# A change to a kernel

A Trainium2 kernel in raw Bass. Each change is traced through the code before it is run; then its result is given, and at the end why.

## The inputs

From the reference program:

~~~python
D_MODEL = 1024
BATCH = 1
SEQ = 512
DEPTH = 2
HEAD_DIM = 64
MLA_HEADS = 6
MLA_NOPE = 64
MLA_ROPE = 32
MLA_V = 64
MLA_Q_LORA = 256
MLA_KV_LORA = 128
NSA_HEADS = 6
NSA_KV_HEADS = 2
NSA_GROUP = NSA_HEADS // NSA_KV_HEADS
NSA_BRANCHES = 3
CMP_LEN = 32
CMP_STRIDE = 16
CMP_HIDDEN = 128
SEL_LEN = 64
SEL_TOPK = 16
WINDOW = 512
SB_HEADS = 4
D_MIX = MLA_HEADS * MLA_V + NSA_HEADS * HEAD_DIM + SB_HEADS * HEAD_DIM
D_FF = 2816
ROPE_THETA = 500000.0
PARTIAL_ROT = HEAD_DIM // 4
Q_BLOCK = 128
EPS = 1e-6
NEG_INF = -1e30
FORCE_SCORE = 1e4
NSA_KV_W = NSA_KV_HEADS * HEAD_DIM
IN_WIDTHS = (MLA_Q_LORA, MLA_KV_LORA, MLA_ROPE,
             NSA_HEADS * HEAD_DIM,
             NSA_KV_W, NSA_KV_W, NSA_KV_W, NSA_KV_W, NSA_KV_W, NSA_KV_W,
             NSA_HEADS * NSA_BRANCHES,
             SB_HEADS * HEAD_DIM, SB_HEADS * HEAD_DIM, SB_HEADS * HEAD_DIM)
D_IN = sum(IN_WIDTHS)
DEPTH_2 = 1
CHUNK = 128
GM_GROUPS = 8
GM_GROUP_DIM = 64
WINDOW_2 = 128
Q_HEADS = 8
def setup_inputs(seed=0):
    out = dict(first_inputs(seed))
    for name, value in second_inputs(seed + 1).items():
        if name != "x":
            out[name + "_2"] = value
    return out
def setup_inputs(seed=0):
    import zlib
    import numpy as np
    out = dict(_drawn_inputs(seed))
    spreads = {}
    factors = {'mla_q_norm': 5.514,
     'mla_kv_norm': 4.479,
     'nsa_gate_bias': 4.326,
     'nsa_cmp_pos_k': 8.0,
     'ffn2_norm': 2.926,
     'attn_norm_g_2': 3.288,
     'gm_v_norm_g_2': 6.896,
     'gm_b_spatial_2': 6.128,
     'attn_sinks_2': 61.112,
     'ffn_norm_g_2': 2.679,
     'router_group_b_2': 3.308,
     'router_expert_b_2': 32.913}
    for name, (base, spread) in spreads.items():
        noise = np.random.default_rng([zlib.crc32(name.encode()), seed]).standard_normal(out[name].shape)
        drawn = base * np.exp(spread * noise) if base else spread * noise
        out[name] = __import__('jax').numpy.asarray(drawn.astype(out[name].dtype))
    for name, factor in factors.items():
        out[name] = (out[name] * factor).astype(out[name].dtype)
    return out
~~~

## The kernel

This version passes the check below. Parts that the changes do not touch are left out, as marked.

~~~python
from contextlib import ExitStack
import numpy as np
import concourse.bass as bass
from concourse import mybir
ALU = mybir.AluOpType
ACT = mybir.ActivationFunctionType
AX = mybir.AxisListType
F32 = mybir.dt.float32
F32R = mybir.dt.float32r
P = 128
S = 512
D = 1024
KC = D // P
TB = S // P
# ... lines 15 to 18 left out
FS = 256
GC = 0.7978845608028654
HD = 64
C_CQ, C_CKV, C_KR, C_NQ, C_KC, C_VC, C_KS, C_VS, C_KW, C_VW, C_G, C_SQ, C_SK, C_SV, C_END = (
    int(v) for v in np.cumsum([0, 256, 128, 32, 384, 128, 128, 128, 128, 128, 128, 18, 256, 256, 256]))
_CONST = {}
# ... lines 25 to 87 left out
MIX = (
# ... lines 89 to 96 left out
    + [("uq", 0, 12, "act"), ("kn", 0, 13, "act"), ("uq", 1, 12, "act"), ("rope", 0, None, "dve")]
    + [j for h in range(1, 5) for j in (("kn", h, 13, "act"), ("uq", h + 1, 12, "act"), ("rope", h, None, "dve"))]
    + [("kn", 5, 13, "act"), ("mv", 0, 13, "act"), ("rope", 5, None, "dve"), ("mv", 1, 13, "act")]
# ... lines 100 to 106 stand in the diff
           ("sb", 3), ("p", 7)] + [("q", c) for c in range(KC)]
OUT_T = {j: T_LIN + len(HEADS) + i for i, j in enumerate(OUT_SEQ)}
T_MIX = T_LIN + len(HEADS) + len(OUT_SEQ)
# ... lines 110 to 113 left out
NHD = len(HEADS)
TLF = TL - NHD
N_SPLIT = 10
LAST_TICKET = {}
# ... lines 118 to 124 stand in the diff
GELU_IN_AT = {("rope", 9): 1, ("rope", 0): 0}
GELU_AT = {("sv", 1): 1, ("uq", 2): 0}
GELU_OUT_AT = {("rope", 12): 1, ("rope", 2): 0}
LAST_TICKET[10] = TICKET["xs_k", 0]
LAST_TICKET[11] = TICKET["rope", 12]
P_LOAD, Q_LOAD = (14, 15, 16, 18), 17
# ... lines 131 to 135 left out
SLOT_DMAS = [2 * NSL + sum(MIX_DMAS[s::3]) for s in range(3)]
SB_PLACE = {0: (0, 0), 1: (1, P), 2: (2, 0), 3: (1, 0)}
UNITS = []
for _kind, _h in HEADS:
    for _i in range(TB):
        br = ["mla"] if _kind == "mla" else ["cmp", "sel", "win"]
        for _b in br:
# ... lines 143 to 149 stand in the diff
def run_slices(eng, n, up_step, down_step):
    up_step(0, 0)
    with eng.Fori(0, (n - 1) // 2) as i:
# ... lines 153 to 157 left out
def build(nc, a, out):
    with ExitStack() as ctx:
        def sb(name, shape):
            return ctx.enter_context(nc.sbuf_tensor(name, shape, F32))
        def sem(name):
            return ctx.enter_context(nc.semaphore(name))
        const = sb("const", [P, _CN])
        def cst(name, rows=P, lo=0, hi=None):
            c0, c1 = _CONST[name]
            return const[0:rows, c0 + lo:(c1 if hi is None else c0 + hi)]
        ident = cst("ident")
# ... lines 169 to 186 left out
        place_of["probs"] = nc.sbuf_base
        probs = sb("probs", [P, 3, S])
        probs_T = sb("probs_T", [P, 2, S])
# ... lines 190 to 192 left out
        cmp_w2 = sb("cmp_w2", [P, 2, HD])
        hid_cmp = sb("hid_cmp", [P, 2, 62])
        cmp_t = sb("cmp_t", [P, 4, 62])
        bias_c = sb("bias_c", [P, 2])
# ... lines 197 to 203 stand in the diff
        rel = sb("rel", [32, 8])
        bs = sb("bs", [8, P])
        rw = sb("rw", [P, KC, 20])
        rb = sb("rb", [P, 20])
        lg = sb("lg", [P, TB, 20])
        rx = sb("rx", [P, 14, TB, 16])
# ... lines 210 to 223 left out
        def view(*dims):
            n = int(np.prod(dims))
            v = arena[:, off[0]:off[0] + n]
            off[0] += n
            if len(dims) == 2:
                v = v.rearrange("p (a b) -> p a b", b=dims[1])
            return v
        q6 = view(6, S)
        k6 = view(6, S)
        mv = view(TB, 384)
        nq = view(3, S)
        nk = view(4, S)
        vsw = view(2 * TB, P)
        vs, vw = (vsw.rearrange("p (b t) d -> p b t d", t=2)[:, :, t, :] for t in range(2))
        sq_T = view(2, S)
        sk_T = view(2, S)
        sv = view(TB, 256)
        pairs, pos_at, cmp_in = [], [], []
        for _ in range(2):
            first = off[0]
            pairs.append(view(2, S))
            pos_at.append(view(16, 2)[:, :, 0])
            cmp_in.append(first)
        assert cmp_in[1] + 2 * S + 31 + 16 * 30 < 18000
# ... lines 248 to 254 stand in the diff
        sig_b = arena[:, 0:KC * S].rearrange("p (a b) -> p a b", b=S)
        bias_t = view(8, 256)
        gv = view(S)
        ab_at = off[0]
        ab_T = view(8, S)
# ... lines 260 to 262 left out
        ws_n = probs_T[:, :, :].rearrange("p a (b c) -> p (a b) c", c=P)
        rrow = rx[0:8, :, :, :].rearrange("p a b c -> p (a b c)")[:, 0:384]
        gelu_t = [probs[:, c, :] for c in range(2)]
# ... lines 266 to 326 left out
        acc = [ctx.enter_context(nc.psum_tensor(f"acc{i}", [P, S], F32)) for i in range(2)]
        score = [ctx.enter_context(nc.psum_tensor(f"score{i}", [P, S], F32)) for i in range(4)]
        turn = [ctx.enter_context(nc.psum_tensor(f"turn{i}", [P, S], F32)) for i in range(2)]
# ... lines 330 to 344 left out
        w_loaded = [sem(f"w_loaded{s}") for s in range(3)]
        small_loaded = sem("small_loaded")
        acc_full = sem("acc_full")
# ... lines 348 to 386 left out
        pt_ready = sem("pt_ready")
# ... lines 388 to 407 left out
        rel_stored = sem("rel_stored")
        bias_loaded = sem("bias_loaded")
# ... lines 410 to 415 stand in the diff
        ab_split = sem("ab_split")
        merged_hi_ready = sem("merged_hi_ready")
# ... lines 418 to 474 left out
        def dmajor(name, p=P):
            return a[name].rearrange("l (c p) f -> l p c f", p=p)
        w_gate = [dmajor("ffn1_w_gate"), dmajor("ffn2_w_gate")]
        w_up = [dmajor("ffn1_w_up"), dmajor("ffn2_w_up")]
        w_down = [dmajor("ffn1_w_down"), dmajor("ffn2_w_down")]
        w_in, w_out = dmajor("w_in"), dmajor("w_out")
        w_uq, w_ukv = dmajor("mla_w_uq"), dmajor("mla_w_ukv")
        x_tok = a["x"].rearrange("a (b p) d -> p (a b) d", p=P)
# ... lines 483 to 489 stand in the diff
        X_ROWS = {"g": 4, "u": 4, "d": 2}
        def s3(s, c, n):
            return slot[s][:, 0:c * n].rearrange("p (c n) -> p c n", n=n)
        SECOND = ([("u", 0), ("u", 256), ("q", 0), ("v", 0), ("v", 256), ("q", 256), ("kv", 0)]
# ... lines 494 to 500 stand in the diff
                 + [("q", c, 2) for c in range(2)] + [("v", b, 3 + b // 2) for b in range(4)]
                 + [("q", c, 5) for c in range(2, 4)] + [("k", 0, 6), ("vtok", 0, 6)]
# ... lines 503 to 505 left out
                 + [("pa", c, 15 + c // 4) for c in range(8)]
                 + [("pb", c, 17 + c // 4) for c in range(8)]
# ... lines 508 to 511 left out
        T2 = {(n, i): j for j, (n, i, _) in enumerate(SEC_T)}
        LAST2 = {ld: j for j, (_, _, ld) in enumerate(SEC_T) if ld is not None}
# ... lines 514 to 516 left out
        def _(sp):
# ... lines 518 to 554 left out
            def ffn(l, ph):
                def load(s, sl, ap):
# ... lines 557 to 560 left out
                    sp.dma_start(s3(s, KC, FS) if s < 2 else s3(2, 2, D), ap).then_inc(w_loaded[s], 16)
# ... lines 562 to 569 left out
            def mix_loads(l):
                wi = w_in[l]
                def cols(s, c0, n, at_=0, w=256):
                    sp.dma_start(s3(s, KC, w)[:, :, at_:at_ + n], wi[:, :, c0:c0 + n]).then_inc(w_loaded[s], 16)
                for n in range(NLM):
# ... lines 575 to 616 left out
                    elif n == 12:
                        sp.dma_start(s3(s, 2, 576), w_uq[l]).then_inc(w_loaded[s], 16)
                    elif n == 13:
                        sp.dma_start(s3(s, 1, 768), w_ukv[l]).then_inc(w_loaded[s], 16)
                    elif n < 12:
                        w1 = a["nsa_cmp_w1_k" if n == 11 else "nsa_cmp_w1_v"][l].rearrange("(c q d) j -> q d c j", q=2, d=HD)
                        for q in range(2):
# ... lines 624 to 630 stand in the diff
                ffn(l, 0)
                mix_loads(l)
                ffn(l, 1)
# ... lines 634 to 636 left out
            for n, (name, c0) in enumerate(SECOND):
# ... lines 638 to 645 left out
                if name == "q":
                    for c in range(2):
                        for g in range(2):
# ... lines 649 to 657 stand in the diff
                    first = {"u": 0, "v": 512, "kv": 1536, "gate": 1792}[name]
                    sp.dma_start(s3(s, KC, 256), w_in2[:, :, first + c0:first + c0 + 256]
                                 ).then_inc(w_loaded[s], 16)
            sp.wait_ge(acc_full, full_at(L, 0, T2["wo", KC - 1] + 1))
# ... lines 662 to 705 left out
        L = DEPTH
        OUT_HEADS = [("mla", h) for h in range(6)] + [("nsa", h) for h in range(6)]
        ROPES = ([(q6[0:96, h, :], "mla", ("uq", h)) for h in range(6)]
# ... lines 709 to 723 left out
        for i in range(6):
            EVAC["uq", i] = (q6[0:96, i, :], 96.0 ** -0.5)
            EVAC["kn", i] = (k6[0:HD, i, :], 1.0)
        for i in range(TB):
            EVAC["mv", i] = (mv[:, i, :], 1.0)
        def taken(eng, l, base, n):
            eng.wait_ge(acc_free[n % 2], free_at(l, base, n + 2))
        def unit_info(n):
            kind, h, i, br, first, last = UNITS[n]
            blk = slice(i * P, (i + 1) * P)
# ... lines 734 to 764 stand in the diff
        @block.tensor
        def _(pe):
            mm = nc.tensor.matmul
            def acc_wait(l, base, n):
                pe.wait_ge(acc_free[n % 2], free_at(l, base, n))
                return acc[n % 2]
            def slot_wait(s, l, n_dmas):
                pe.wait_ge(w_loaded[s], at(l, 16 * SLOT_DMAS[s], 16 * n_dmas))
            def window_bias():
                pe.wait_ge(const_loaded, 16)
                pe.wait_ge(params_loaded, N_PARAMS)
                mm(turn[1][0:8, 0:384], rel[:, :], cst("bucket_rows", rows=32), start=True, stop=True
                   ).then_inc(rel_full, 1)
            def sum_squares(k, sq, n_direct):
# ... lines 779 to 782 left out
                mm(turn[0][:, :], cst("ones"), sums, start=False, stop=True).then_inc(ssq_full, 1)
            def slices(l, ph):
                base, gub = (B1, B2)[ph], ph * 2 * NSL
                def half(sl, w):
# ... lines 787 to 792 left out
                    hi, lo = [t[:, :].rearrange("p (c n) -> p c n", n=FS) for t in (w_hi[w], w_lo[w])]
# ... lines 794 to 815 left out
                def down(sl, par, last):
# ... lines 817 to 819 left out
                    hi, lo = [t[:, :].rearrange("p (c n) -> p c n", n=D) for t in (w_hi[tile], w_lo[tile])]
# ... lines 821 to 856 left out
            def by_token(ps, s, width, col, n, blocks, n_k=KC, src=h_T):
                for j, b in enumerate(blocks):
                    for kc in range(n_k):
                        m = mm(ps[:, j * n:(j + 1) * n], src[:, kc, b * P:(b + 1) * P],
                               s3(s, n_k, width)[:, kc, col:col + n], start=kc == 0, stop=kc == n_k - 1)
                return m
            def attend(l, per, u0, n_units, info, s_done, fr, fbase, head0):
                def scores(n):
                    u = info(n)
                    if n >= 4:
                        pe.wait_ge(s_done, at(l, per, u0 + n - 3))
                    mm(score[n % 4][:, 0:u["w"]], u["q"], u["k"], start=True, stop=True).then_inc(s_full, 1)
                def turns(n):
                    u = info(n)
# ... lines 871 to 890 stand in the diff
                AHEAD = 3
                for n in range(min(AHEAD, n_units)):
# ... lines 893 to 900 left out
            def mix(l):
                def compress(kv, j0, j1):
                    name, ld = (("xs_k", 11), ("xs_v", 10))[kv]
                    if j0 == 0:
                        slot_wait(ld % 3, l, NSL + sum(MIX_DMAS[ld % 3:ld + 1:3]))
# ... lines 906 to 915 left out
                for n, (name, i, ld, who) in enumerate(MIX):
                    if ld is not None and ld < N_SPLIT:
                        pe.wait_ge(mix_w_split, at(l, N_SPLIT, ld + 1))
                    elif ld is not None:
                        s = ld % 3
                        slot_wait(s, l, NSL + sum(MIX_DMAS[s:ld + 1:3]))
# ... lines 922 to 929 left out
                    if (name, i) == ("kc", 0):
# ... lines 931 to 934 left out
                        mm(turn[1][:, :], cst("ones"), probs[:, 2, :], start=True, stop=True).then_inc(lssq_full, 1)
# ... lines 936 to 974 left out
                    elif name == "rope":
                        t, kind, _ = ROPES[i]
# ... lines 977 to 1026 left out
                def out_first(c):
# ... lines 1028 to 1033 left out
                    for kc in range(6):
                        cols = slice(kc * 256 + (c % 2) * P, kc * 256 + (c % 2) * P + P)
                        hi, lo = out_hi[j % 2][:, cols], out_lo[P_LOAD[j] % 3][:, cols]
# ... lines 1037 to 1065 left out
                slot_wait(ld % 3, l, NSL + sum(MIX_DMAS[ld % 3:ld + 1:3]))
# ... lines 1067 to 1109 left out
            def chunk_of(ps, ld, width, col, hi, lo, kcs, n_k, ready=None, sem_=h_split):
# ... lines 1111 to 1125 left out
            def linear2(n, name, i, ld, kcs=range(KC), ready=None):
                ps = acc_wait(L, 0, n) if kcs[0] == 0 else acc[n % 2]
                pe.wait_ge(sec_split, ld + 1)
                hi, lo = (h_hi, h_lo) if name == "u" else mix_h
# ... lines 1130 to 1145 left out
            def sliding_and_gates():
                u0 = L * NU
                def scores(n):
# ... lines 1149 to 1151 left out
                    mm(score[n % 2][:, 0:u["w"]], u["q"], u["k"], start=True, stop=True).then_inc(s_full, 1)
                def turns(n):
                    u = swa_info(n)
                    pe.wait_ge(p_ready, u0 + n + 1)
                    if n >= 2:
                        pe.wait_ge(pt_ready, u0 + n - 1)
                    for j in range(len(u["v"])):
                        m = nc.tensor.transpose(turn[n % 2][:, j * P:(j + 1) * P],
                                                probs[:, n % 3, j * P:(j + 1) * P], ident)
                    m.then_inc(t_full, 1)
                def values(n):
                    u = swa_info(n)
                    t = u["head"]
                    if u["begin"] and t >= 2:
# ... lines 1166 to 1176 stand in the diff
                scores(0)
                scores(1)
                half_gate(0)
# ... lines 1180 to 1192 left out
            for n, (name, i, ld) in enumerate(SEC_T):
# ... lines 1194 to 1199 left out
                if name in ("u", "q", "k"):
                    linear2(n, name, i, ld, ready={("u", 0): 3 * KC * L, ("q", 0): 3 * KC * L + KC}.get((name, i)))
                    if (name, i) == ("u", 0):
# ... lines 1203 to 1205 left out
                        mm(turn[1][:, :], cst("ones"), o_T[:, KC - 1, :], start=False, stop=True).then_inc(ssq_full, 1)
                    if (name, i) == ("u", 3):
                        pe.wait_ge(summed, 3 * L + 2)
                        mm(turn[0][:, :], cst("ones"), gated2[0], start=True, stop=True).then_inc(ssq_full, 1)
# ... lines 1210 to 1233 left out
                elif name in ("pa", "pb"):
                    c0 = 0 if name == "pa" else 4
                    if i == 0:
                        pe.wait_ge(ab_split, c0 + 4)
# ... lines 1238 to 1242 left out
                elif name == "route":
                    for kc in range(KC):
                        if kc == 2:
# ... lines 1246 to 1248 left out
                            mm(turn[0][:, :], cst("ones"), route_sq[KC - 1], start=False, stop=True).then_inc(ssq_full, 1)
# ... lines 1250 to 1255 left out
                elif name == "rank":
                    every = member[:, :, :].rearrange("p b e -> p (b e)")
                    mm(score[3][:, 64:128], cst("ones"), every, start=True, stop=True).then_inc(counts_full, 1)
# ... lines 1259 to 1274 left out
            def gate_or_up(t, bank, n, q):
                for j in range(2):
                    pe.wait_ge(x_lo_ready[t], n * 2 + j + 1)
                    hi, lo = (w[t][j][:, :].rearrange("p (c f) -> p c f", f=XF) for w in (x_hi, x_lo))
# ... lines 1279 to 1289 left out
            def down_x(n, extra=None):
                pe.wait_ge(xhid_split, n + 1)
                pe.wait_ge(yslot_ready, n + 1)
                for j in range(2):
# ... lines 1294 to 1298 left out
                    hi, lo = (w[t][j][:, :].rearrange("p (c d) -> p c d", d=D) for w in (x_hi, x_lo))
# ... lines 1300 to 1350 left out
        def _(act):
            fn = nc.scalar.activation
            def split_weights(l, ph, w, sl, tile=None):
                tile = w if tile is None else tile
                dmas = ph * (NSL + sum(MIX_DMAS[w::3]))
                act.wait_ge(w_loaded[w], at(l, 16 * SLOT_DMAS[w], 16 * dmas + sl * 16 + 16))
                fn(w_hi[tile][:, :], slot[w][:, :], ACT.Copy).then_inc(w_hi_ready[w], 1)
            def split_mix(l, n):
                dmas = NSL + sum(MIX_DMAS[n % 3:n + 1:3])
                act.wait_ge(w_loaded[n % 3], at(l, 16 * SLOT_DMAS[n % 3], 16 * dmas))
# ... lines 1361 to 1363 left out
                fn(mix_w[n % 2][0][:, 0:w], slot[n % 3][:, 0:w], ACT.Copy).then_inc(mix_w_hi_ready, 1)
            def split_second(n):
                s = n % 3
                act.wait_ge(w_loaded[s], 16 * (L * SLOT_DMAS[s] + sum(SEC_DMAS[s:n + 1:3])))
                if n >= 3:
                    act.wait_ge(acc_full, full_at(L, 0, LAST2[n - 2] + 1))
                fn(sec_hi(n)[:, :], slot[s][:, :], ACT.Copy).then_inc(sec_hi_ready, 1)
            def norm_both():
                k = 3 * L
                split_second(0)
                for c in range(KC):
                    act.wait_ge(x_final, k * KC + c + 1)
                    fn(h_hi[:, c, :], x_T[:, c, :], ACT.Copy, scale=g_both[:, 1, c:c + 1]).then_inc(h_hi_ready, 1)
                    fn(h_T[:, c, :], x_T[:, c, :], ACT.Square).then_inc(squared, 1)
                act.drain()
                for c in range(KC):
                    fn(o_T[:, c, :], h_T[:, c, :], ACT.Copy, scale=g_both[:, 0, c:c + 1]).then_inc(squared, 1)
# ... lines 1381 to 1384 left out
                fn(rt[:, :], rt[:, :], ACT.Exp, scale=-0.5).then_inc(rstd_ready, 1)
                split_second(2)
                for c in range(KC):
                    act.wait_ge(h_ready, c + 1)
                    fn(mix_h[0][:, c, :], h_T[:, c, :], ACT.Copy).then_inc(h_hi_ready, 1)
                split_second(3)
            def row_scale(k):
# ... lines 1392 to 1394 left out
                fn(rstd[:, :], rstd[:, :], ACT.Exp, scale=-0.5).then_inc(rstd_ready, 1)
# ... lines 1396 to 1408 left out
            def slices(l, ph):
                gub, fb = ph * 2 * NSL, (F1, F2)[ph]
                def step(sl):
# ... lines 1412 to 1424 left out
                    for c in range(2):
                        fn(et[:, c, :], gated[c], ACT.Tanh, scale=0.5).then_inc(sig_ready, 1)
# ... lines 1427 to 1432 left out
            def attend(l, per, u0, n_units, info, fr, fbase, head0, dest, sink):
                def exps(n):
                    u = info(n)
# ... lines 1436 to 1439 left out
                    src = probs[:, n % 3, 0:w] if sink else score[st][:, 0:w]
                    m = fn(probs[:, n % 3, 0:w], src, ACT.Exp, bias=stats[:, 0, st:st + 1],
                           accum_out=stats[:, 1, st:st + 1])
                    if sink:
                        m = fn(stats[:, 3, st:st + 1], sinks[:, u["h"]:u["h"] + 1], ACT.Exp,
# ... lines 1445 to 1456 stand in the diff
                        t, c = head0 + u["head"], u["head"] // 2
                        act.wait_ge(pv_done, at(l, per, u0 + n + 1))
                        fn(dest[u["out"], c, :], acc[t % 2][u["out"], :], ACT.Copy
                           ).then_inc(acc_free[t % 2], 1)
                        if u["head"] % 2 == 1:
                            act.drain()
                            fn(o_hi[:, c, :], dest[:, c, :], ACT.Copy).then_inc(o_hi_ready, 1)
# ... lines 1464 to 1472 left out
            def mix(l):
                split_mix(l, 1)
                row_scale(l * 3 + 1)
                for n, (name, i, ld, who) in enumerate(MIX):
                    if who == "act":
                        act.wait_ge(acc_full, mix_full(l, n + 1))
                        if name == "cmp":
# ... lines 1480 to 1486 stand in the diff
                                cols = slice(j * 256, (j + 1) * 256)
                                m = fn(t[:, cols], acc[n % 2][:, cols], ACT.Copy, scale=rstd_T[:, 2 * i + j:2 * i + j + 1])
                        else:
                            t, sc = EVAC[name, i]
                            m = fn(t, acc[n % 2][0:t.shape[0], 0:t.shape[1]], ACT.Copy, scale=sc)
# ... lines 1492 to 1494 left out
                    if (name, i) in GELU_AT:
                        act.wait_ge(gelu_pre, at(l, 2, 2 - GELU_AT[name, i]))
                        fn(cmp_t[:, 2, :], cmp_t[:, 1, :], ACT.Tanh, scale=GC).then_inc(gelu_exp, 1)
# ... lines 1498 to 1502 left out
                    if (name, i) == ("ckv", 0):
                        taken(act, l, BM, n)
                        fn(probs[:, :, :], lora[:, 0:3, :], ACT.Square).then_inc(lsq_ready, 1)
                    if (name, i) == ("ks", 0):
# ... lines 1507 to 1510 left out
                        fn(et[:, :, :], et[:, :, :], ACT.Exp, scale=-0.5).then_inc(lrstd_ready, 1)
                    if name == "gate":
                        taken(act, l, BM, n)
                        fn(gates_e[:, :, :], gates[:, :, :], ACT.Exp, scale=-1.0).then_inc(gate_exp, 1)
                attend(l, NU, 0, NU, unit_info, l, BM, T_LIN, o_T, False)
                def split_out(j):
                    ld = P_LOAD[j]
                    act.wait_ge(w_loaded[ld % 3], at(l, 16 * SLOT_DMAS[ld % 3], 16 * (NSL + sum(MIX_DMAS[ld % 3:ld + 1:3]))))
                    if j >= 2:
                        act.wait_ge(acc_full, mix_full(l, OUT_T["p", 2 * j - 3] + 1))
                    fn(out_hi[j % 2][:, :], slot[ld % 3][:, 0:1536], ACT.Copy).then_inc(out_hi_ready, 1)
# ... lines 1522 to 1540 left out
                def sb_out(h):
# ... lines 1542 to 1544 left out
                    fn(o_T[r, 6 + h // 2, :], acc[t % 2][r, :], ACT.Copy).then_inc(acc_free[t % 2], 1)
# ... lines 1546 to 1582 left out
            def gelu_tanh(j):
                act.wait_ge(gelu_pre, 2 * L + j + 1)
                fn(gelu_t[j % 2][:, :], gelu_t[j % 2][:, :], ACT.Tanh, scale=2 * GC).then_inc(gelu_exp, 1)
            def sliding_and_gates():
# ... lines 1587 to 1595 left out
                def evac_turn(n):
# ... lines 1597 to 1600 left out
                    fn(probs_T[:, n % 2, 0:w], turn[n % 2][:, 0:w], ACT.Copy).then_inc(pt_ready, 1)
# ... lines 1602 to 1620 left out
                for n in range(NSW):
# ... lines 1622 to 1626 left out
                    if n == SV_STEP:
                        for c in range(4):
                            act.wait_ge(ab_ready, 4)
                            fn(ab_hi[c], ab_T[:, c, :], ACT.Copy).then_inc(ab_hi_ready, 1)
# ... lines 1631 to 1634 left out
                for c in range(4, 8):
                    fn(ab_hi[c], ab_T[:, c, :], ACT.Copy).then_inc(ab_hi_ready, 1)
            TANH_AT = {("q", 0): (0,), ("q", 1): (1,), ("v", 0): (2,), ("v", 1): (3,), ("v", 2): (4, 5), ("v", 3): (6, 7)}
            for n, (name, i, ld) in enumerate(SEC_T):
                if (name, i) == ("gate", 0):
                    sliding_and_gates()
                if name in ("v", "q", "k", "vtok"):
                    act.wait_ge(acc_full, full_at(L, 0, n + 1))
                    ps = acc[n % 2][:, :]
                    if name == "v":
                        b, hf = i % 2, i // 2
                        m = fn(vtok[:, 2 * b:2 * b + 2, hf * 256:(hf + 1) * 256],
                               ps.rearrange("p (a b) -> p a b", b=256), ACT.Copy, scale=0.5)
# ... lines 1648 to 1654 stand in the diff
                if ld is not None and name != "gate" and LAST2[ld] == n and 3 < ld + 2 < NSEC:
                    split_second(ld + 2)
                for j in TANH_AT.get((name, i), ()):
                    gelu_tanh(j)
                if name == "k":
                    act.wait_ge(ssq_full, 3 * L + 2)
                    fn(rstd[:, :], turn[0][:, :], ACT.Ln, scale=1.0 / D, bias=eps[:, :])
                    act.wait_ge(ln_pre, 1)
                    fn(lnst[:, 2, :], lnst[:, 1, :], ACT.Ln, scale=1.0 / 512, bias=eps[:, :])
                    act.drain()
                    fn(rstd[:, :], rstd[:, :], ACT.Exp, scale=-0.5).then_inc(rstd_ready, 1)
                    fn(lnst[:, 3, :], lnst[:, 2, :], ACT.Exp, scale=-0.5).then_inc(ln_rstd, 1)
                if name == "pb":
                    act.wait_ge(merged_ready, i + 1)
                    fn(merged_hi[:, i, :], sig_a[:, i, :], ACT.Copy).then_inc(merged_hi_ready, 1)
                if name == "route":
                    k = 3 * L + 2
                    for c in range(KC):
                        act.wait_ge(x_final, k * KC + c + 1)
                        fn(route_sq[c], x_T[:, c, :], ACT.Square).then_inc(squared, 1)
                        fn(h_T[:, c, :], x_T[:, c, :], ACT.Copy, scale=gains[:, k, c:c + 1]).then_inc(h_ready, 1)
# ... lines 1676 to 1680 left out
                    for j in range(2 * TB):
                        act.wait_ge(htok_full, j + 1)
                        fn(h_tok[:, j // 2, (j % 2) * S:(j % 2 + 1) * S], turn[j % 2][:, :], ACT.Copy,
                           scale=rstd_T[:, j // 2:j // 2 + 1]).then_inc(htok_ready, 1)
# ... lines 1685 to 1688 left out
            def split_x(t, n):
                for j in range(2):
                    act.wait_ge(x_loaded_w[t][j], n * 16 + 16)
                    fn(x_hi[t][j][:, :], x_raw[t][j], ACT.Copy).then_inc(x_hi_ready[t], 1)
# ... lines 1693 to 1697 left out
            def hidden_out(n):
                act.wait_ge(xhid_turned, n + 1)
                fn(xhid_hi[:, :, :], turn[0][:, :].rearrange("p (c t) -> p c t", t=P), ACT.Copy).then_inc(xhid_hi_ready, 1)
# ... lines 1701 to 1707 left out
            def step(n, q, first=False, last=None, fresh=False):
# ... lines 1709 to 1713 left out
                fn(sig, score[q][:, :], ACT.Tanh, scale=0.5).then_inc(xsig_ready, 1)
# ... lines 1715 to 1720 left out
                else:
                    for j in range(2):
                        act.wait_ge(xe_loaded[j], last * 16 + 16)
                        fn(x_hi["g"][j][:, :], x_raw["g"][j], ACT.Copy).then_inc(xe_hi_ready, 1)
# ... lines 1725 to 1729 left out
            fn(rx[:, 1, :, 0:4], rx[:, 0, :, 0:4], ACT.Exp).then_inc(route_exp, 1)
            act.wait_ge(route_pre, 2)
            fn(rx[:, 11, :, 0:1], rx[:, 10, :, 0:1], ACT.Exp).then_inc(route_exp, 1)
# ... lines 1733 to 1753 left out
            for n in range(2 * TB):
                act.wait_ge(x_turned, n + 1)
                fn(x_rows[:, n // 2, (n % 2) * S:(n % 2 + 1) * S], turn[n % 2][:, :], ACT.Copy).then_inc(xtok_ready, 1)
            fn(fin[:, 1, :], eps[:, :].broadcast_to([P, TB]), ACT.Sqrt)
            act.drain()
            for b in range(TB):
                act.wait_ge(fin_pre, b + 1)
                fn(y_got[:, 2 * b + 1, :], y_got[:, 2 * b, :], ACT.Square, accum_out=fin[:, 0, b:b + 1])
                if b % 2 == 1:
                    two = slice(b - 1, b + 1)
                    act.drain()
                    fn(fin[:, 1, two], fin[:, 0, two], ACT.Sqrt, scale=1.0 / D, bias=eps[:, :]).then_inc(fin_rstd, 1)
        @block.vector
        def _(dve):
# ... lines 1768 to 1782 left out
            def low(l, nth, c):
                hi, lo = mix_h if nth == 1 else (h_hi, h_lo)
# ... lines 1785 to 1804 left out
            def window_row():
# ... lines 1806 to 1808 left out
                V.tensor_tensor(rrow, turn[1][0:8, 0:384], cst("window_row", rows=8), ALU.add).then_inc(relrow_ready, 1)
# ... lines 1810 to 1947 left out
            def mix(l):
# ... lines 1949 to 1966 left out
                for n, (name, i, ld, who) in enumerate(MIX):
# ... lines 1968 to 1995 left out
                    elif name == "rope":
                        t, kind, _ = ROPES[i]
# ... lines 1998 to 2006 left out
                        elif i >= 11:
# ... lines 2008 to 2012 left out
                            V.memset(nk[HD:P, own, :], 0.0).then_inc(rope_ready, 1)
# ... lines 2014 to 2040 left out
                def add_out(part, c):
                    t = OUT_T[part, c]
                    dve.wait_ge(acc_full, mix_full(l, t + 1))
                    V.tensor_tensor(x_T[:, c, :], acc[t % 2][:, :], x_T[:, c, :], ALU.add).then_inc(acc_free[t % 2], 1)
# ... lines 2045 to 2089 left out
            def route(n, ps):
# ... lines 2091 to 2110 left out
                V.tensor_tensor(member[:, :, :], rx[:, 7, :, :], rx[:, 9, :, :], ALU.add).then_inc(member_ready, 1)
# ... lines 2112 to 2114 left out
                for k in range(2):
                    V.tensor_tensor(id_vals[:, TB * k:TB * k + TB, :].rearrange("p b (e t) -> p b e t", t=2),
                                    rx[:, 7 + 2 * k, :, :].unsqueeze(3).broadcast_to([P, TB, NX, 2]),
                                    tok[:, k].unsqueeze(2).broadcast_to([P, TB, NX, 2]), ALU.mult)
            def route_weights():
                dve.wait_ge(route_exp, 1)
                V.tensor_reduce(rx[:, 12, :, 6:7], rx[:, 1, :, 0:4], AX.X, ALU.add)
                dve.wait_ge(route_exp, 2)
                V.tensor_scalar(rx[:, 12, :, 7:8], rx[:, 11, :, 0:1], 1.0, None, ALU.add)
                dve.drain()
                V.tensor_tensor(rx[:, 12, :, 7:8], rx[:, 12, :, 7:8], rx[:, 12, :, 6:7], ALU.mult)
                dve.drain()
                V.reciprocal(rx[:, 12, :, 8:9], rx[:, 12, :, 7:8])
                dve.drain()
# ... lines 2129 to 2134 stand in the diff
                dve.wait_ge(xt_full, c + 1)
                V.tensor_copy(x_T[:, c, :], turn[c % 2][:, :]).then_inc(x_final, 1)
                dve.drain()
# ... lines 2138 to 2247 left out
            def sliding_and_gates():
# ... lines 2249 to 2275 left out
                for n in range(NSW):
# ... lines 2277 to 2284 left out
                    if n == SV_STEP:
                        for i in range(4):
                            t = T2["sv", i]
                            dve.wait_ge(acc_full, full_at(L, 0, t + 1))
                            V.tensor_tensor(ab_T[:, i, :], acc[t % 2][:, :], u_T[:, i, :], ALU.mult
# ... lines 2290 to 2297 left out
                for c in range(4, 8):
                    ab_low(c)
# ... lines 2300 to 2305 stand in the diff
                     ("v", 3): ((gelu_at, 6), (gelu_out, 5), (gelu_at, 7), (gelu_out, 6)), ("q", 2): ((gelu_out, 7),)}
            for n, (name, i, ld) in enumerate(SEC_T):
                ps = acc[n % 2]
                if (name, i) == ("gate", 0):
                    sliding_and_gates()
                    taken(dve, L, 0, T2["gate", 14])
                    taken(dve, L, 0, T2["gate", 15])
                if name in ("pa", "pb", "wo", "routet"):
                    dve.wait_ge(acc_full, full_at(L, 0, n + 1))
                if name == "pa":
                    V.scalar_tensor_tensor(sig_a[:, i, :], sig_a[:, i, :], 1.0, ps[:, :], ALU.add, ALU.mult
                                           ).then_inc(acc_free[n % 2], 1)
                elif name == "pb":
# ... lines 2319 to 2323 left out
                    if i >= 1:
                        merged_low(i - 1)
# ... lines 2326 to 2331 stand in the diff
                if (name, i) == ("pb", 7):
                    merged_low(7)
# ... lines 2334 to 2399 left out
            def step(n, q, first=False, last=None):
# ... lines 2401 to 2411 left out
                V.scalar_tensor_tensor(xhid, xhid, 0.5, score[2 + q][:, :], ALU.mult, ALU.mult).then_inc(xhid_ready, 1)
# ... lines 2413 to 2466 left out
        def _(pool):
# ... lines 2468 to 2470 left out
            pool.dma_start(rel_dram, rrow.unsqueeze(1).broadcast_to([8, P, 384])).then_inc(rel_stored, 16)
            pool.wait_ge(rel_stored, 16)
            pool.wait_ge(acc_full, full_at(L, 0, T2["u", 1] + 1))
# ... lines 2474 to 2523 left out
~~~

## The check

Each version is built for the chip and then run in the instruction-level simulator with its race detector on. The run must end, and the outputs must be finite and agree with the reference within bounds. A version can fail by a data race, a semaphore race, a deadlock, NaN or inf, wrong values, a read of memory that it has not written, or a refusal by the build. The simulator fills memory that was never written with NaN and refuses most reads of bytes that still belong to an earlier tile. The race detector takes semaphore waits and drains, with what follows from them, as order. Queue order serves between TensorE's matmuls and transposes, except in the row-tile case below; on another engine it does not order a compute instruction's write after an earlier compute instruction's read, whatever the distance. It also counts as data races, when nothing orders them, two engines on one PSUM bank and 32-partition quadrant, reads included; two matmuls from different row tiles of one tiling mode into one bank and quadrant; and two Pool instructions in which different Q7 cores both read or both write the same 16 partitions, the cores being counted from each operand's start partition. A wait on an engine's compute instruction covers its earlier compute instructions. Most reads of SBUF or PSUM bytes last written under another tensor's name are refused, padding included.

## Change 1, to the kernel above

~~~diff
--- before.py
+++ after.py
@@ -100,7 +100,8 @@
     + [("rope", 6, None, "dve"), ("mv", 2, 13, "act"), ("mv", 3, 13, "act"), ("cmp", 0, None, "act")]
 )
 TICKET = {(j[0], j[1]): i for i, j in enumerate(MIX)}
-HEADS = [("mla", h) for h in range(6)] + [("nsa", h) for h in range(6)]
+NSA_ORDER = (0, 3, 1, 4, 2, 5)
+HEADS = [("mla", h) for h in range(6)] + [("nsa", h) for h in NSA_ORDER]
 SB_HEADS = 4
 T_LIN = len(MIX)
 OUT_SEQ = [("p", 0), ("p", 1), ("p", 2), ("p", 3), ("sb", 0), ("p", 4), ("sb", 1), ("p", 5), ("p", 6), ("sb", 2),
@@ -118,7 +119,7 @@
 for _i, _j in enumerate(MIX):
     if _j[2] is not None:
         LAST_TICKET[_j[2]] = _i
-MIX_DMAS = [1, 3, 4, 3, 1, 2, 1, 1, 1, 1, 2, 2, 1, 1, 1, 1, 1, 1, 1]
+MIX_DMAS = [1, 3, 4, 3, 1, 2, 1, 1, 1, 1, 2, 2, 1, 1, 3, 3, 3, 1, 3]
 W_OUT0 = 14
 NLM = len(MIX_DMAS)
 COMPRESS_AFTER = {("sk", 1): (1, 0, 8), ("rope", 8): (1, 8, 16), ("sv", 1): (0, 0, 8), ("rope", 11): (0, 8, 16)}
@@ -143,7 +144,8 @@
             UNITS.append((_kind, _h, _i, _b, _b == br[0], _b == br[-1]))
 NU = len(UNITS)
 NSA_HALF = lambda h: (h // 3, h % 3)
-SWA_UNITS = [(h, i) for h in range(8) for i in range(TB)]
+SWA_ORDER = (0, 4, 1, 5, 2, 6, 3, 7)
+SWA_UNITS = [(h, i) for h in SWA_ORDER for i in range(TB)]
 NX = 16
 XF = 512
 XG = 2048
@@ -197,7 +199,7 @@
         stats = sb("stats", [P, 4, 4])
         gates = sb("gates", [P, TB, 18])
         gates_e = sb("gates_e", [P, TB, 18])
-        vcmp = sb("vcmp", [31, 2, HD])
+        vcmp = sb("vcmp", [P, 2, HD])
         kcmp_T = sb("kcmp_T", [P, 2, 31])
         lnst = sb("lnst", [P, 4, TB])
         sinks = sb("sinks", [P, 8])
@@ -248,7 +250,7 @@
         off[0] = 2048
         vtok = view(TB, S)
         q2 = view(4, S)
-        k2 = view(S)
+        k2 = [view(S), rx[:, :, :, :].rearrange("p a b c -> p (a b c)")[:, 0:S]]
         v2 = view(TB, P)
         sig_a_at = off[0]
         sig_a = view(KC, S)
@@ -410,6 +412,7 @@
         merged_ready = sem("merged_ready")
         sec_hi_ready = sem("sec_hi_ready")
         sec_split = sem("sec_split")
+        keys_padded = sem("keys_padded")
         swa_free = [sem(f"swa_free{i}") for i in range(2)]
         ab_ready = sem("ab_ready")
         ab_hi_ready = sem("ab_hi_ready")
@@ -483,7 +486,7 @@
         y_tok = out.rearrange("a (b p) d -> p (a b) d", p=P)
         x_in = o_T[:, :, :].rearrange("p a b -> p (a b)").rearrange("p (b d) -> p b d", d=D)
         w_in2, w_out2 = dmajor("w_in_2")[0], dmajor("w_out_2")[0]
-        w_pa, w_pb = dmajor("w_proj_a_2")[0], dmajor("w_proj_b_2")[0]
+        w_pa = dmajor("w_proj_a_2")[0]
         x_src = {"g": a["expert_w_gate_2"].rearrange("a e (p c) f -> (a e) p c f", c=KC),
                  "u": a["expert_w_up_2"].rearrange("a e (p c) f -> (a e) p c f", c=KC),
                  "d": a["expert_w_down_2"].rearrange("a e (p c) d -> (a e) p c d", c=4)}
@@ -494,7 +497,7 @@
                   + [("gate", c) for c in range(0, 2048, 256)]
                   + [("pa", 0), ("pa", 512), ("pb", 0), ("pb", 512)]
                   + [("wo", c) for c in range(0, 1024, 256)])
-        SEC_DMAS = [4 if n == "q" else 1 for n, _ in SECOND]
+        SEC_DMAS = [{"q": 4, "pb": 2}.get(n, 1) for n, _ in SECOND]
         NSEC = len(SECOND)
         SEC_T = ([("wst", b, None) for b in range(2)]
                  + [("u", c, c // 2) for c in range(4)]
@@ -624,7 +627,13 @@
                             sp.dma_start(s3(s, 16, P)[q * HD:(q + 1) * HD], w1[q]).then_inc(w_loaded[s], 16)
                     elif n != Q_LOAD:
                         j = P_LOAD.index(n)
-                        sp.dma_start(s3(s, 6, 256), w_out[l][:, 0:6, j * 256:(j + 1) * 256]).then_inc(w_loaded[s], 16)
+                        oc = slice(j * 256, (j + 1) * 256)
+                        sp.dma_start(s3(s, 6, 256)[:, 0:3, :], w_out[l][:, 0:3, oc]).then_inc(w_loaded[s], 16)
+                        for g in range(2):
+                            r0 = 384 + 192 * g
+                            sp.dma_start(s3(s, 6, 256)[g * HD:(g + 1) * HD, 3:6, :],
+                                         a["w_out"][l, r0:r0 + 192, oc].rearrange("(c p) f -> p c f", p=HD)
+                                         ).then_inc(w_loaded[s], 16)
                     else:
                         sp.dma_start(s3(s, 2, D), w_out[l][:, 6:8, :]).then_inc(w_loaded[s], 16)
             for l in range(DEPTH):
@@ -649,9 +658,13 @@
                             h = c0 // 128 + c + 4 * g
                             sp.dma_start(s3(s, KC, 256)[:, :, 128 * c + 64 * g:128 * c + 64 * g + 64],
                                          w_in2[:, :, 1024 + HD * h:1024 + HD * h + HD]).then_inc(w_loaded[s], 16)
-                elif name in ("pa", "pb"):
-                    sp.dma_start(s3(s, 4, 512), (w_pa if name == "pa" else w_pb)[:, :, c0:c0 + 512]
-                                 ).then_inc(w_loaded[s], 16)
+                elif name == "pa":
+                    sp.dma_start(s3(s, 4, 512), w_pa[:, :, c0:c0 + 512]).then_inc(w_loaded[s], 16)
+                elif name == "pb":
+                    for g in range(2):
+                        sp.dma_start(s3(s, 4, 512)[g * HD:(g + 1) * HD, :, :],
+                                     a["w_proj_b_2"][0, 256 * g:256 * (g + 1), c0:c0 + 512]
+                                     .rearrange("(c p) f -> p c f", p=HD)).then_inc(w_loaded[s], 16)
                 elif name == "wo":
                     sp.dma_start(s3(s, KC, 256), w_out2[:, :, c0:c0 + 256]).then_inc(w_loaded[s], 16)
                 else:
@@ -734,31 +747,32 @@
             w = (i + 1) * P
             if kind == "mla":
                 q, k = q6[0:96, h, blk], k6[0:96, h, 0:w]
-                v = [mv[:, j, h * HD:(h + 1) * HD] for j in range(i + 1)]
+                v = [mv[:, j, (h // 2) * P:(h // 2 + 1) * P] for j in range(i + 1)]
+                at_head = h
             else:
                 g, c = NSA_HALF(h)
                 q = nq[:, c, blk]
                 if br == "cmp":
                     w = 31
-                    k, v = kcmp_T[:, g, :], [vcmp[:, g, :]]
+                    k, v = kcmp_T[:, g, :], [vcmp[:, :, :].rearrange("p a b -> p (a b)")]
                 else:
                     k = nk[:, K_TILE[br][g], 0:w]
                     vt = vs if br == "sel" else vw
-                    v = [vt[:, j, g * HD:(g + 1) * HD] for j in range(i + 1)]
+                    v = [vt[:, j, :] for j in range(i + 1)]
+                at_head = 6 + NSA_ORDER.index(h)
             return dict(q=q, k=k, v=v, w=w, i=i, h=h, br=br, first=first, last=last,
-                        out=slice((h % 2) * HD, (h % 2) * HD + HD), blk=blk,
-                        head=(0 if kind == "mla" else 6) + h,
+                        out=slice((at_head % 2) * HD, (at_head % 2) * HD + HD), blk=blk,
+                        head=at_head,
                         end=last and i == TB - 1, begin=first and i == 0)
         def swa_info(n):
             h, i = SWA_UNITS[n]
             g, c = h // 4, h % 4
             lo = max(0, i - 1)
-            r = slice(g * HD, (g + 1) * HD)
-            return dict(q=q2[r, c, i * P:(i + 1) * P], k=k2[r, lo * P:(i + 1) * P],
-                        v=[v2[:, j, g * HD:(g + 1) * HD] for j in range(lo, i + 1)],
+            return dict(q=q2[:, c, i * P:(i + 1) * P], k=k2[g][:, lo * P:(i + 1) * P],
+                        v=[v2[:, j, :] for j in range(lo, i + 1)],
                         w=(i + 1 - lo) * P, i=i, h=h, first=True, last=True, br="swa",
-                        out=slice((h % 2) * HD, (h % 2) * HD + HD), blk=slice(i * P, (i + 1) * P),
-                        head=h, end=i == TB - 1, begin=i == 0)
+                        out=slice(g * HD, (g + 1) * HD), blk=slice(i * P, (i + 1) * P),
+                        head=2 * c + g, end=i == TB - 1, begin=i == 0)
         K_TILE = {"sel": (1, 0), "win": (2, 3)}
         NSW = len(SWA_UNITS)
         U2 = DEPTH * NU
@@ -871,20 +885,18 @@
                     pe.wait_ge(p_ready, at(l, per, u0 + n + 1))
                     if n >= 2:
                         pe.wait_ge(pt_ready, at(l, per, u0 + n - 1))
-                    w = min(u["w"], P)
                     for j in range(len(u["v"])):
-                        m = nc.tensor.transpose(turn[n % 2][0:w, j * P:(j + 1) * P],
-                                                probs[:, n % 3, j * P:j * P + w], ident)
+                        m = nc.tensor.transpose(turn[n % 2][:, j * P:(j + 1) * P],
+                                                probs[:, n % 3, j * P:(j + 1) * P], ident)
                     m.then_inc(t_full, 1)
                 def values(n):
                     u = info(n)
-                    w = min(u["w"], P)
                     t = head0 + u["head"]
                     if u["begin"]:
                         acc_wait(fr, fbase, t)
                     pe.wait_ge(pt_ready, at(l, per, u0 + n + 1))
                     for j, v in enumerate(u["v"]):
-                        m = mm(acc[t % 2][u["out"], u["blk"]], v[0:w, :], probs_T[0:w, n % 2, j * P:(j + 1) * P],
+                        m = mm(acc[t % 2][:, u["blk"]], v, probs_T[:, n % 2, j * P:(j + 1) * P],
                                start=u["first"] and j == 0, stop=u["last"] and j == len(u["v"]) - 1,
                                skip_group_check=True)
                     m.then_inc(pv_done, 1)
@@ -1166,11 +1178,12 @@
                         pe.wait_ge(swa_free[t % 2], t // 2)
                     pe.wait_ge(pt_ready, u0 + n + 1)
                     for j, v in enumerate(u["v"]):
-                        m = mm(score[2 + t % 2][u["out"], u["blk"]], v, probs_T[:, n % 2, j * P:(j + 1) * P],
+                        m = mm(score[2 + t % 2][:, u["blk"]], v, probs_T[:, n % 2, j * P:(j + 1) * P],
                                start=j == 0, stop=j == len(u["v"]) - 1, skip_group_check=True)
                     m.then_inc(pv_done, 1)
                 taken(pe, L, 0, T2["vtok", 0])
                 taken(pe, L, 0, T2["k", 0])
+                pe.wait_ge(keys_padded, 1)
                 def half_gate(m):
                     g = m // 2
                     linear2(T2["gate", g], "gate", g, 7 + g // 2, range(4 * (m % 2), 4 * (m % 2) + 4))
@@ -1445,12 +1458,11 @@
                                bias=stats[:, 0, st:st + 1])
                     m.then_inc(exp_ready, 1)
                 def evac_turn(n):
-                    u = info(n)
-                    r, w = min(u["w"], P), len(u["v"]) * P
+                    w = len(info(n)["v"]) * P
                     act.wait_ge(t_full, at(l, per, u0 + n + 1))
                     if n >= 2:
                         act.wait_ge(pv_done, at(l, per, u0 + n - 1))
-                    fn(probs_T[0:r, n % 2, 0:w], turn[n % 2][0:r, 0:w], ACT.Copy).then_inc(pt_ready, 1)
+                    fn(probs_T[:, n % 2, 0:w], turn[n % 2][:, 0:w], ACT.Copy).then_inc(pt_ready, 1)
                 def head_out(n):
                     u = info(n)
                     if u["end"]:
@@ -1480,7 +1492,8 @@
                             for g in range(2):
                                 r = slice(g * HD, (g + 1) * HD)
                                 fn(kcmp_T[r, g, :], acc[n % 2][r, 0:31], ACT.Copy, scale=0.5)
-                            m = fn(vcmp.rearrange("p a b -> p (a b)"), acc[n % 2][0:31, 64:192], ACT.Copy, scale=0.5)
+                            m = fn(vcmp[0:31, :, :].rearrange("p a b -> p (a b)"), acc[n % 2][0:31, 64:192], ACT.Copy,
+                                   scale=0.5)
                         elif name in ("vsw", "sv"):
                             t, _ = EVAC[name, i]
                             for j in range(2):
@@ -1648,7 +1661,9 @@
                     elif name == "q":
                         m = fn(q2[:, i, :], ps, ACT.Copy, scale=HD ** -0.5)
                     elif name == "k":
-                        m = fn(k2, ps, ACT.Copy)
+                        for g in range(2):
+                            r = slice(g * HD, (g + 1) * HD)
+                            m = fn(k2[g][r, :], acc[n % 2][r, :], ACT.Copy)
                     elif name == "vtok":
                         m = fn(v2.rearrange("p a b -> p (a b)"), ps, ACT.Copy)
                     m.then_inc(acc_free[n % 2], 1)
@@ -2129,6 +2144,7 @@
                 V.tensor_tensor(rx[:, 12, :, 9:10], rx[:, 12, :, 8:9], rx[:, 11, :, 0:1], ALU.mult)
             V.memset(eps_sq[:, :], EPS * EPS)
             V.memset(kcmp_T[:, :, :], 0.0)
+            V.memset(vcmp[:, :, :], 0.0)
             V.memset(arena[:, cmp_in[1] + 2 * S:18000], 0.0)
             V.memset(eps[:, :], EPS).then_inc(eps_ready, 1)
             for c in range(KC):
@@ -2300,6 +2316,10 @@
             def gelu_at(j):
                 taken(dve, L, 0, T2["u", j] if j < 4 else T2["v", 2 + (j - 4) // 2])
                 gelu_in(j)
+            def pad_keys():
+                taken(dve, L, 0, T2["u", 3])
+                V.memset(k2[0][HD:P, :], 0.0)
+                V.memset(k2[1][0:HD, :], 0.0).then_inc(keys_padded, 1)
             GELU2 = {("q", 0): ((gelu_at, 0),), ("q", 1): ((gelu_at, 1), (gelu_out, 0)),
                      ("v", 0): ((gelu_at, 2), (gelu_out, 1)), ("v", 1): ((gelu_at, 3), (gelu_out, 2)),
                      ("v", 2): ((gelu_at, 4), (gelu_out, 3), (gelu_at, 5), (gelu_out, 4)),
@@ -2326,6 +2346,7 @@
                 for part, j in GELU2.get((name, i), ()):
                     part(j)
                 if (name, i) == ("q", 2):
+                    pad_keys()
                     center()
                 if ld is not None and name != "gate" and LAST2[ld] == n and 3 < ld + 2 < NSEC:
                     split_second(ld + 2)
~~~

### Trace

1. The diff, hunk by hunk.
- NSA heads run as 0,3,1,4,2,5. `MIX_DMAS` 14, 15, 16, 18 go from 1 to 3.
- `SWA_ORDER` pairs heads c and c+4.
- `vcmp` becomes [P,2,HD].
- `k2` becomes two tiles. The second is the first 512 words of `rx`.
- `keys_padded` is a new semaphore.
- `w_pb` goes and `SEC_DMAS` for "pb" becomes 2. The "p" and "pb" loads are re-blocked per 64-row half.
- `unit_info`/`swa_info`: v is 128 columns wide, q and k are 128 rows in the sliding part, and `head` follows the order.
- `turns`, `values`, `evac_turn` use full partitions. The sliding values write all of `score[2 + t % 2]`, and PE waits on `keys_padded`.
- ACT writes `vcmp[0:31]` and each half of `k2[g]`. DVE zeroes `vcmp`.
- `pad_keys` zeroes the other halves of `k2`, at ("q", 2).

2. NSA order against `w_out`. The index in `NSA_ORDER` gives h=0→6, 3→7, 1→8, 4→9, 2→10, 5→11. So `at_head % 2` equals g = h//3, and `at_head // 2` is 3+c. `head_out` stores head 3g+c at rows g*64, chunk 3+c. The load takes rows 384+192g, split "(c p)" with p=64. At chunk c, that is global row 384+64(3g+c). The layouts agree. For MLA, `mv` columns (h//2)*128 hold heads 2k and 2k+1, and `out` takes half h%2: correct.

3. Do the DMA counts agree? A "p" load issues 1+2 = 3 DMAs, each +16, and entries 14, 15, 16, 18 are 3. Load 17 is one DMA, entry 1. `SLOT_DMAS` and the waits sum the same list. A "pb" load issues 2 and `SEC_DMAS` says 2. The halves go to disjoint partitions, and a wait is for the full total of the load. No count is off.

4. Sliding layout. `q2` chunk c holds head c in rows 0-63 and head c+4 in rows 64-127, from `h = c0 // 128 + c + 4 * g`. With `k2[g]` zero in the other half, q·k over 128 rows gives head 4g+c only. `head=2 * c + g` runs 0,1,...,7 over `SWA_ORDER`, so `swa_free[t % 2]` keeps its turn. The output goes to rows g*64, chunk c. The "pb" weights take rows 256g+64c, which is head 4g+c. That is right too.

5. Compressed units with full transposes. MLA has 24 units, so a cmp unit is n = 24+3k and always uses `probs[:, 0, :]`. Columns 31 to 127 are stale there. The last MLA unit in that slot is n=21, h=5, i=1, width 256, so these words were written and are finite. After the transpose they meet rows 31-127 of `vcmp`. The new `V.memset(vcmp[:, :, :], 0.0)` zeroes those rows, and ACT later writes only rows 0-30. Stale times zero is zero. The memset stands before `V.memset(eps...).then_inc(eps_ready, 1)`, so a wait on that covers it. The wait lines on `eps_ready` are left out, but `kcmp_T`, memset beside it, needs the same order before ACT's write.

6. Full-height PSUM writes. `acc[t % 2][:, u["blk"]]` now covers four quadrants. `start` clears bits over the bank, but earlier column blocks of the head are finished and keep their data. Within one block, cmp starts and sel and win follow without start. The previous tenant of the bank is covered by `acc_wait` at `begin`. In `turn[n % 2]`, the next write waits `pt_ready` at n-1, after the evacuation of n-2. For `probs_T`, ACT waits `pv_done` at n-1. These waits name instructions, not rows, so the wider accesses stay inside them.

7. The arena tile `k2[0]`: offset 6144 to 6656, where `mv` lay in the mix. `pad_keys` waits `taken(dve, L, 0, T2["u", 3])`, an evacuation in the second block, past all `mv` reads by PE. ACT later writes rows 0-63 and the memset writes rows 64-127, disjoint. The size is the same, so `v2` and `sig_a` do not move.

8. Who else uses the bytes of `k2[1]`? `rrow = rx[0:8, :, :, :]...[:, 0:384]`. DVE writes it in `window_row`, then Pool runs `pool.dma_start(rel_dram, rrow...).then_inc(rel_stored, 16)`. That DMA reads partitions 0-7, words 0-383. The new `V.memset(k2[1][0:HD, :], 0.0)` writes partitions 0-63, words 0-511 of the same tensor. These overlap, so the memset must come after the DMA's read.

9. What orders it? The printed wait on `rel_stored` is Pool's own, `pool.wait_ge(rel_stored, 16)`. Pool then waits `acc_full` for ("u", 1), a wait on PE that tells nobody anything. The next thing that could carry the news out is `bias_loaded`, on the bias load. Its consumer is the biased score of the sliding part, and DVE enters that at ("gate", 0). `pad_keys` runs at ("q", 2), before that. Its only wait is on `acc_free`, incremented by evacuations of `u` chunks. PE's chain needs h, weights and splits. No printed step of it depends on the Pool DMA. DVE's own `relrow_ready` increment is what starts the DMA, so it precedes the read and gives no order after it.

10. Could another edge exist? The lines between are partly left out, and a wait on `bias_loaded` or `rel_stored` by DVE before ("q", 2) could stand there. In the earlier version the next printed writer of `rx` was the route computation, far behind the sliding part, so nothing shown called for an earlier wait. The Trainium skill's DMA page, "DMA: Bandwidth & Descriptors", names the completion semaphore as the ordering an author has. Time elapsed does not count for the detector.

11. Later users of `k2[1]`. PE reads it after `keys_padded` and after `taken` for ("k", 0). ACT's write to rows 64-127 does not meet `rrow`. Route writes `rx` only after "wo", behind the sliding reads. `keys_padded` gets one increment and one wait for 1. DVE reaches it from evacuations that PE has already fed, so no cycle arises.

12. Weighing. Layouts, counts, zero padding and PSUM turns hold. The one open access is the DVE memset of `k2[1]` rows 0-7 over `rrow`, which the Pool DMA reads with no printed order to DVE. In practice the DMA is long finished, so values would be right, but the detector works by order. The forecast is a data race in SBUF between that DMA read and the memset, with a left-out wait as the remaining chance of a pass.

Verdict before the run: it fails with a data race (chance of passing: 30 in 100).

### Result

The version failed with a data race.

~~~text
RaceCondition: Single-core race (core 0)
WRITE(rx) without proper synchronization with prior op READ(rx) that updates rel_stored to 16, but this WRITE only waited on rel_stored >= 0. The prior op is SDMA packets on SWDGE queue 0 (qPoolDynamic) engines 0,1,2,3,4,5,6,7 (#0 on engine 0).
Prior Instruction I-17204 :  PL DMACopy wait:S[acc_full]>=143 out=[dt.float32@rel_scratch_set:[[384, 1024], [1, 1], [1, 384]]] in=[dt.float32@rx_set:[[896, 8], [0, 128], [1, 384]]] queue=qPoolDynamic mode=Copy oob_is_err=True cce_op=AluOpType.bypass single_packet=False ant_dge_precooked=False  update:S[rel_stored]+=16
Current Instruction I-16078 : DVE Memset out=[dt.float32@rx_set:[[896, 64], [1, 512]]] mode=Const constant=0  update:S[keys_padded]++1
~~~

## Trying a fix

Steps 8 and 9 found this fault. The current DVE Memset, I-16078, writes 64 partitions by 512 words of `rx`. The prior Pool DMACopy, I-17204, reads 8 partitions by 384 words. Its `rel_stored` reaches 16, while DVE waited only for 0.

~~~diff
--- before.py
+++ after.py
@@ -2320,4 +2320,5 @@
                 taken(dve, L, 0, T2["u", 3])
                 V.memset(k2[0][HD:P, :], 0.0)
+                dve.wait_ge(rel_stored, 16)
                 V.memset(k2[1][0:HD, :], 0.0).then_inc(keys_padded, 1)
             GELU2 = {("q", 0): ((gelu_at, 0),), ("q", 1): ((gelu_at, 1), (gelu_out, 0)),
~~~

DVE now waits for the full 16 of `rel_stored` directly before the memset of `k2[1]`, so the DMA's read is ordered first. The DMA ran before that memset in the failing run, so it cannot depend on it, and a deadlock is unlikely. No count or space changes. What remains is a second fault behind this one, in left-out users of `rx` or of the arena, or wrong values from the new layouts. Chance of passing: 86 in 100.

The patched version passed the check.

The run confirms that the wait on `rel_stored` removes the race and that no second failure stood behind it; the patched version was not run on a chip. It cures the fault: the memset of `k2[1]` can no longer come before the DMA's read ends. Given up is only the freedom of that memset, and of DVE's later work, to overlap the DMA. Another mend, not tried, would move the tile: `rx` has 14 * 4 * 16 = 896 words per partition, so a 512-word view of words 384 to 895 would miss `rrow`. Whether left-out lines use those words at that time is not shown.

## Why change 1 failed

The rule is the stated check's: an engine's write after another engine's or a DMA's read needs order from semaphore waits and drains, with what follows from them, that reaches the writer. The Trainium skill's page "DMA: Bandwidth & Descriptors" agrees. Before the change `k2` was a view of the arena alone and the padding memset did not exist, so nothing wrote keys or padding over `rrow`. A chip has no such order either: a late DMA would store zeros as window bias. Whether it would be late there is not run.

The trace in hindsight. The forecast was right, and steps 8 and 9, which decide the case, hold: the message confirms the overlap and the missing edge.

Step 9's "DVE's own `relrow_ready` increment is what starts the DMA" is incomplete: the message shows the DMA also holding for `S[acc_full]>=143`, a wait in left-out lines. Step 12's "In practice the DMA is long finished" was a guess, and nothing printed measures that margin.

Steps 9 and 10 rested on left-out lines for the absence of a DVE wait; "only waited on rel_stored >= 0" settles that doubt. Step 5's order for `vcmp` and step 11's placing of the route's `rx` writes also rested on unseen lines. The patched version passed with both unchanged.

To carry over. When a change lays a new tile over an existing buffer, list every other view of those bytes, DMA sources included. For each earlier read of them, by a DMA or by an engine, find the wait or drain that orders the new write after it. For a DMA's read, a wait for the full count of its completion semaphore, made by the writing engine or passed on to it by a further wait, is enough.
